# A change to a kernel

A Trainium2 kernel in raw Bass. Each change is traced through the code before it is run; then its result is given, and at the end why.

## The inputs

From the reference program:

~~~python
D_MODEL = 1024
BATCH = 1
SEQ = 256
DEPTH = 2
CHUNK = 64
N_MIXERS = 2
N_LAYERS_A = (DEPTH + N_MIXERS - 1) // N_MIXERS
N_LAYERS_B = DEPTH // N_MIXERS
CONV_A_WIDTH = 31
CONV_B_WIDTH = 3
N_GROUPS = 4
EXPERTS_PER_GROUP = 8
N_EXPERTS = N_GROUPS * EXPERTS_PER_GROUP
TOP_K = 2
D_EXPERT = D_MODEL // 2
ROUTE_BLOCK = 128
ALPHA = (2.0 * DEPTH) ** 0.25
BETA = (8.0 * DEPTH) ** -0.25
LN_EPS = 1e-5
HEAD_DIM = 64
ROPE_THETA = 10000.0
A_HEADS = 8
A_CONFIGS = ((128, 1), (512, 4), (2048, 16))
B_HEADS = 8
B_KV_HEADS = 2
B_WINDOW = 128
C_HEADS = 8
IDX_HEADS = 8
IDX_DIM = 64
TOPK_MAX = 256
QUERY_BLOCK = 128
BAND_BLOCK = 128
D_FF = 2816
DN_ALPHA = (2 * DEPTH) ** 0.25
DN_BETA = (8 * DEPTH) ** -0.25
A_W = A_HEADS * HEAD_DIM
B_QW = B_HEADS * HEAD_DIM
B_KW = B_KV_HEADS * HEAD_DIM
C_W = C_HEADS * HEAD_DIM
D_IN = sum(IN_SIZES)
_drawn_inputs = setup_inputs
def setup_inputs(seed=0):
    out = dict(first_inputs(seed))
    for name, value in second_inputs(seed + 1).items():
        if name != "x":
            out[name + "_2"] = value
    return out
def setup_inputs(seed=0):
    import zlib
    import numpy as np
    out = dict(_drawn_inputs(seed))
    spreads = {}
    factors = {'a_b_in': 6.142,
     'a_b_dw': 4.054,
     'a_ln_g': 15.743,
     'a_ln_b': 15.8,
     'a_b_out': 8.837,
     'r_b_group': 11.284,
     'r_b_expert': 7.376,
     'sink_b_2': 23.839,
     'mix_ln_b': 2.694,
     'ffn_ln_g': 2.783,
     'ffn_ln_b': 2.968}
    for name, (base, spread) in spreads.items():
        noise = np.random.default_rng([zlib.crc32(name.encode()), seed]).standard_normal(out[name].shape)
        drawn = base * np.exp(spread * noise) if base else spread * noise
        out[name] = __import__('jax').numpy.asarray(drawn.astype(out[name].dtype))
    for name, factor in factors.items():
        out[name] = (out[name] * factor).astype(out[name].dtype)
    return out
~~~

## The kernel

This version passes the check below. Parts that the changes do not touch are left out, as marked.

~~~python
from collections import namedtuple
from contextlib import ExitStack
import numpy as np
import concourse.bass as bass
from concourse import mybir
F32 = mybir.dt.float32
F32R = mybir.dt.float32r
U32 = mybir.dt.uint32
I32 = mybir.dt.int32
ALU = mybir.AluOpType
ACT = mybir.ActivationFunctionType
AX = mybir.AxisListType.X
P = 128
T = 256
D = 1024
KC = 8
# ... lines 17 to 19 left out
DEPTH = 2
ALPHA = (2.0 * DEPTH) ** 0.25
EPS = 1e-5
NEG = -1e30
GONE = -3e38
CW = 31
SLOT = 2048
NSLOT = 6
AREA = 13312
UNITS = 3
AHEAD = 2
SEG = ((0, 128), (128, 384))
C_ID, C_INV, C_SAME, C_PERM, C_MA, C_MB, C_MC, C_IO, C_IG, C_TRI, C_I5 = 0, 128, 129, 161, 289, 673, 1057, 1441, 1473, 1505, 1633
# ... lines 33 to 39 stand in the diff
TWO_PI = 2.0 * np.pi
SHM, SCM, GM, SHF, SCF, GF = range(6)
Unit = namedtuple("Unit", "piece cut shape low")
# ... lines 43 to 96 left out
    def mark(self, name, *label, by=1):
        if name not in self.sems:
            self.sems[name] = self.make(name)
        assert self.owner.setdefault(name, self.now) == self.now, (name, label)
        self.count[name] = self.count.get(name, 0) + by
        if self.blank:
            self.value[name, label] = self.count[name]
        assert self.value[name, label] >= self.count[name], (name, label)
        return self.sems[name], by
    def at(self, name, *label):
        if self.blank and (name, label) not in self.value:
            return None, 1
        assert self.value[name, label] > 0
        return self.sems[name], self.value[name, label]
# ... lines 111 to 185 left out
def program(nc, I, out):
    with ExitStack() as ctx:
        def sb(name, shape, dt=F32):
            return ctx.enter_context(nc.sbuf_tensor(name, shape, dt))
        sig = Signals(lambda name: ctx.enter_context(nc.semaphore(name)))
        mark, at = sig.mark, sig.at
        const = sb("const", [P, NCONST])
        ident = const[:, C_ID:C_ID + P]
        perm = const[:, C_PERM:C_PERM + P]
        tri = const[:, C_TRI:C_TRI + P]
        i5 = const[:, C_I5:C_I5 + 512]
        ones = sb("ones", [P, P])
        ring = sb("ring", [P, NSLOT, SLOT])
        xa = sb("xa", [P, 2, D])
        vv = sb("vv", [P, 2, D])
        hh = sb("hh", [P, KC, T], F32R)
        hl = sb("hl", [P, KC, T], F32R)
# ... lines 203 to 209 stand in the diff
        gb = sb("gb", [P, D])
        lnp = sb("lnp", [P, 2, D])
        cos = sb("cos", [P, T])
        sin = sb("sin", [P, T])
# ... lines 214 to 220 left out
        sink = sb("sink", [P, 2, 8, 2])
        sinkr = sb("sinkr", [P, 16])
        YB = [ctx.enter_context(nc.psum_tensor(f"y{i}", [P, 512], F32)) for i in range(4)]
        WB = [ctx.enter_context(nc.psum_tensor(f"w{i}", [P, 512], F32)) for i in range(4)]
        def area(off, *shape):
            return area_of(arena, off, *shape)
# ... lines 227 to 234 left out
        var, rsd = small[:, 212:214], small[:, 214:216]
        uA = area(0, KC, 288)
# ... lines 237 to 262 stand in the diff
        sc = area(144, 2, 8)
        ef = area(160, 2, 32)
        oh_ = area(224, 2, 2, 32)
# ... lines 266 to 269 left out
        sg = area(488, 4, 4)
# ... lines 271 to 274 left out
        Cg = area(8960, 2, 2, 512)
        hd = ht[:, 2, :, :]
        he = ht[:, 3, :, :].rearrange("p a (b c s) -> p a b c s", b=2, c=2)
        ye = area(11008, 2, 2, 512)
        ct = ht[:, 1, :, :]
        tmpc = ht[:, 0, :, :].rearrange("p a b -> p (a b)")
# ... lines 281 to 310 left out
        pieces, units, first = [], [], {}
        wanted = []
        def block(src, k, n):
# ... lines 314 to 319 stand in the diff
            want_unit((name, c0), src[:, c0:c0 + n], KC, n, lambda w: w[:, :, q * P:(q + 1) * P], (KC, P), low)
        def want_row(name, src, k, low="v"):
            j, q = divmod(k, 2)
# ... lines 323 to 344 left out
        def want_hybrid(key, l):
# ... lines 346 to 382 left out
            for k in range(KC):
                want_row((key, "out"), I["w_out_2"][l], k)
        for kc in range(KC):
# ... lines 386 to 394 stand in the diff
            want_ada(1, 0, kc)
        want_stage("a_out")
# ... lines 397 to 415 left out
        piece_of, unit_list = {}, [w for w in wanted if w[0] == "unit"]
        fenced = []
        n_seen = 0
        for w in wanted:
            if w[0] == "fence":
                fenced.append(n_seen)
            n_seen += w[0] == "unit"
# ... lines 423 to 429 stand in the diff
                pieces[piece_of[key]]["units"].append(i)
                units.append(Unit(piece_of[key], lambda r, cut=cut, view=view: cut(view(r)), shape, low))
        n_seen = 0
        for w in wanted:
# ... lines 434 to 438 left out
            elif w[0] == "ada":
                _, l, cb, kc = w
# ... lines 441 to 469 left out
        for l in range(DEPTH):
            y_of[f"n{l}0"], y_of[f"n{l}1"], y_of[f"n{l}2"] = ("f1", l), (("hy", l), "out"), ("f2", l)
        ln_src = {"mix0": (I["mix_ln_g"][0:1, :], I["mix_ln_b"][0:1, :]), "ffn0": (I["ffn_ln_g"][0:1, :], I["ffn_ln_b"][0:1, :]),
                  "mix1": (I["mix_ln_g"][1:2, :], I["mix_ln_b"][1:2, :]), "ffn1": (I["ffn_ln_g"][1:2, :], I["ffn_ln_b"][1:2, :])}
# ... lines 474 to 485 stand in the diff
            return at("h_hi_s" if u % 2 == 0 else "h_hi_v", n, u)
        def lo_done(n, u):
            return at("h_lo_g" if u % 2 == 0 else "h_lo_v", n, u)
        def sync_engine(sp):
            def late(l):
                sp.wait_ge(*at("late_blocks", l))
                any_ = sp.value_load(blk_n[0:1, 0:1], min_val=0, max_val=1)
                with sp.If(any_ != 0):
                    sp.drain().then_inc(late_all[l], 1)
                    sp.wait_ge(late_all[l], 5)
                    with sp.Fori(0, 3) as r:
                        with sp.Fori(0, E) as x:
                            here = sp.value_load(blk_n[0:1, bass.ds(r * E + x + 1, 1)], min_val=0, max_val=1)
                            with sp.If(here != 0):
                                for h in range(4):
                                    dst = ring[:, h, :].rearrange("p (k u n) -> p k u n", k=2, u=2)
                                    for q, nm in enumerate(("e_w_gate", "e_w_up")):
                                        src = I[nm][l].rearrange("e (h k p) n -> p h e k n", h=4, p=P)[:, h, bass.ds(x, 1), :, :]
# ... lines 504 to 542 left out
        def tensor_engine(pe):
            def ada(l, cb, kc):
                n = piece_of["ada", l, cb, kc]
                if kc == 0:
                    if (l, cb) == (0, 0):
# ... lines 548 to 568 stand in the diff
                for h in range(2):
                    for q in range(4):
                        c = 8 * (GM if which == 0 else GF) + 4 * h + q
                        ins = pe.matmul(banks[h][:, q * P:(q + 1) * P], mcol[:, l, c:c + 1].to_broadcast([P, P]), ident, start=True, stop=True)
                    ins.then_inc(*mark("gate_rows", l, which, h))
# ... lines 574 to 604 left out
            def out_rows(key, started=False):
                i0 = first[key]
                for k in range(KC):
                    if k < KC - 3:
                        pe.wait_ge(*low_done(i0 + k))
                        pe.wait_ge(*at("z_hi", key, k))
                        pe.wait_ge(*at("z_lo", key, k))
                        row(key, k, KC, i0 + k, hh[:, k, :], hl[:, k, :], 0, started)
                        row(key, k, KC, i0 + k, hh[:, k, :], hl[:, k, :], 1, started).then_inc(*mark("w_used", i0 + k))
                for t in range(2):
                    for k in range(KC - 3, KC):
                        if t == 0:
                            pe.wait_ge(*low_done(i0 + k))
                            pe.wait_ge(*at("z_hi", key, k))
                            pe.wait_ge(*at("z_lo", key, k))
                        ins = row(key, k, KC, i0 + k, hh[:, k, :], hl[:, k, :], t, started)
                        if t == 1:
                            ins.then_inc(*mark("w_used", i0 + k))
                        elif k == KC - 1:
                            ins.then_inc(*mark("y_half", key))
            def mixer_a():
                i0 = first["a"]
                def conv(f):
                    n = f - CONV_V
# ... lines 629 to 643 stand in the diff
                        pe.wait_ge(*at("conv_v", CW - 1, f))
# ... lines 645 to 649 left out
                for f in range(KC):
                    b = WB[f % 2]
                    if f >= 2:
# ... lines 653 to 695 stand in the diff
                    b = WB[2 * f % 4]
# ... lines 697 to 1073 left out
            ada_turn(0, 0)
            pe.wait_ge(*at("ones", 0))
            mixer_a()
# ... lines 1077 to 1082 stand in the diff
            mixer_b()
            spread(1, 0, WB[0:2])
            pe.wait_ge(*at("gate_wide", 1, 0, 1))
# ... lines 1086 to 1110 left out
        def weight_lows(e, who, upto):
            while made[who] < upto:
                i = made[who]
                made[who] += 1
                u = units[i]
                if u.low == who:
                    hi, lo = halves(i)
                    e.wait_ge(*at("w_high", i))
                    e.tensor_tensor(shaped(lo, u.shape), u.cut(ring[:, u.piece % NSLOT, :]), shaped(hi, u.shape).bitcast(F32),
                                    ALU.subtract).then_inc(*mark("w_low_" + who, i))
# ... lines 1121 to 1127 stand in the diff
            def spread(l, which, banks):
                for h in range(2):
                    ve.wait_ge(*at("gate_rows", l, which, h))
                    ve.tensor_scalar(gb[:, h * 512:(h + 1) * 512], WB[banks[h]][:, :], 1.0, None, ALU.add).then_inc(
                        *mark("gate_wide", l, which, h))
# ... lines 1133 to 1178 left out
            def norm(n, gate, prime):
                key = y_of[n]
                nx = norms.index(n) - 1
                def half(t, h):
                    y = YB[2 * t + h]
                    v = vv[:, t, h * 512:(h + 1) * 512]
                    xs = xa[:, t, h * 512:(h + 1) * 512]
                    if (t, h) == (0, 0):
# ... lines 1187 to 1193 stand in the diff
                            ve.wait_ge(*at("gate_wide", int(n[3]), 0, 1))
# ... lines 1195 to 1230 left out
            def mixer_a():
                todo = []
                def add_tap(j, f):
# ... lines 1234 to 1239 left out
                    else:
                        ve.wait_ge(*at("conv_v", j - 1, f))
                        ve.scalar_tensor_tensor(accA[:, f, :], uA[:, f, j:j + T], dw[:, j, f:f + 1], accA[:, f, :], ALU.mult, ALU.add).then_inc(
                            *mark("conv_v", j, f))
                i0 = first["a"]
                for f in range(KC):
                    weight_lows(ve, "v", i0 + 2 * f + 4)
# ... lines 1247 to 1261 stand in the diff
                ve.wait_ge(*at("a_sum", 0))
                for f in range(KC):
                    ve.scalar_tensor_tensor(accA[:, f, :], WB[0][:, 0:T], -1.0 / D, accA[:, f, :], ALU.mult, ALU.add).then_inc(
# ... lines 1265 to 1281 stand in the diff
                magic = 1.5 * 2.0 ** 23
                ve.wait_ge(*at("angle", 1))
                ve.tensor_scalar(kq, red, float(np.float32(1 / TWO_PI)), magic, ALU.mult, ALU.add).then_inc(*mark("angle", 2))
                ve.wait_ge(*at("angle", 2))
                ve.tensor_scalar(kq, kq, -magic, None, ALU.add).then_inc(*mark("angle", 3))
                for i, cst in enumerate(split_const(TWO_PI, 4, 10)):
                    ve.wait_ge(*at("angle", 3 + i))
                    ve.scalar_tensor_tensor(red, kq, -cst, red, ALU.mult, ALU.add).then_inc(*mark("angle", 4 + i))
                ve.wait_ge(*at("angle", 7))
                ve.tensor_scalar(red, red, float(np.float32(3.1415925)), float(np.float32(-3.1415925)), ALU.min, ALU.max).then_inc(
                    *mark("angle", 8))
                ve.wait_ge(*at("sines", 1))
# ... lines 1294 to 1302 stand in the diff
                    weight_lows(ve, "v", i0 + 3 * f + 5)
# ... lines 1304 to 1319 left out
            def moe(l, n):
# ... lines 1321 to 1327 left out
                def both(name, make, after=None):
# ... lines 1329 to 1334 left out
                        make(t).then_inc(*mark("route_v", l, name, t))
# ... lines 1336 to 1346 stand in the diff
                ve.wait_ge(*at("logits_turned", l))
# ... lines 1348 to 1384 left out
                def choose(g):
# ... lines 1386 to 1389 left out
                    for t in range(2):
                        ve.tensor_scalar(Sg[:, u, t, :], i5, sg[:, g, 2 * t:2 * t + 1], None, ALU.is_equal).then_inc(
                            *mark("chosen", l, g, t))
# ... lines 1393 to 1412 stand in the diff
                        v(("all", r), lambda: ve.tensor_tensor(slot_all[:, :], slot_all[:, :], jk[:, 0, 0:4], ALU.add))
# ... lines 1414 to 1420 left out
                def gathered(g, kc):
                    u = g % 2
                    ve.wait_ge(*at("gathered", l, g, kc))
                    if g >= 2 and kc == 1:
                        ve.wait_ge(*at("ring_read", piece_of["up", l, 8 * (g - 2) + 7, 3]))
                    ve.tensor_scalar(xg[:, u, kc, :], bank_of(("gather", g, kc)), ab[:, 0, kc:kc + 1], ab[:, 1, kc:kc + 1], ALU.mult,
                                     ALU.add).then_inc(*mark("xg_v", l, g, kc))
                order = moe_banks()
                def bank_of(what):
                    return WB[order.index(what) % 4][:, :]
# ... lines 1431 to 1439 stand in the diff
                    if e_ < E:
# ... lines 1441 to 1453 left out
                    if e_ < E:
# ... lines 1455 to 1459 left out
                        ve.tensor_copy(he[:, i, :, :, :].rearrange("p c h s -> p (c h s)"), b[:, 0:T]).then_inc(*mark("he", l, e_))
                        g = e_ // 8 + 1
                        if g < 4 and e_ % 2:
# ... lines 1463 to 1468 stand in the diff
                    late(l)
# ... lines 1470 to 1678 left out
            def branch_last(key, br):
                n = first[key]
                for s in projs:
                    if s[0] == "branch" and s[1:] == (br, 1, 1):
                        return n
# ... lines 1684 to 1689 stand in the diff
                ve.tensor_tensor(cw4[a], const[:, C_SAME:C_SAME + 32].unsqueeze(1).to_broadcast([P, GROUPS, 32]),
                                 dw4[:, a, :].unsqueeze(2).to_broadcast([P, GROUPS, 32]), ALU.mult).then_inc(*mark("cw4", a))
# ... lines 1692 to 1744 left out
        def scalar_engine(ac):
            def to_feature(n):
                def affine(u):
                    ac.wait_ge(*at("x_turned", n, u))
                    ac.wait_ge(*at("ab", n, 1))
                    for q in range(2):
                        f = 2 * u + q
                        ins = ac.activation(ht[:, u, q, :], WB[u][:, q * T:(q + 1) * T], ACT.Identity, bias=ab[:, 1, f:f + 1],
                                            scale=ab[:, 0, f:f + 1])
# ... lines 1754 to 1764 left out
            def z_high(key, k, dst, src, *ready):
                ac.wait_ge(*at(*ready))
                ac.copy(dst, src).then_inc(*mark("z_hi", key, k))
            def ada_row(l, cb):
# ... lines 1769 to 1787 stand in the diff
                    weight_highs(ac, i0 + 2 * f + 4)
                    if f >= 4:
                        ac.wait_ge(*at("a_u", f - 4))
# ... lines 1791 to 1818 stand in the diff
                    ac.activation(sqA[:, f, :], accA[:, f, :], ACT.Silu, bias=col("a_ln_b", f), scale=col("a_ln_g", f)).then_inc(
                        *mark("a_z", f))
# ... lines 1821 to 1826 stand in the diff
            def mixer_b():
                i0 = first["b"]
# ... lines 1829 to 1844 left out
            def moe(l, n):
# ... lines 1846 to 1848 left out
                def gathered(g, kc):
                    u = g % 2
                    ac.wait_ge(*at("gathered", l, g, kc))
                    if g >= 2 and kc == 0:
# ... lines 1853 to 1864 stand in the diff
                        *mark("route_s", l, "gsum", t))
                for t in range(2):
                    ac.wait_ge(*at("route_v", l, "eneg", t))
                    ac.activation(sc[:, t, 3:4], m8[:, t, 1, 1:2], ACT.Exp, bias=sc[:, t, 0:1]).then_inc(*mark("route_s", l, "e2", t))
# ... lines 1869 to 1873 left out
                for e_ in range(E + 3):
# ... lines 1875 to 1889 left out
                    if e_ < E:
                        if e_ % 2 == 0:
# ... lines 1892 to 1895 left out
                            ac.copy(ct[:, i, :], bank_of(("weights", e_ // 2))[:, 0:T]).then_inc(*mark("ct", l, e_ // 2))
# ... lines 1897 to 1903 stand in the diff
            def late(l):
# ... lines 1905 to 2017 left out
                    n += 2 if s[0] == "va" else 1
# ... lines 2019 to 2029 stand in the diff
            to_feature("ffn0")
# ... lines 2031 to 2048 left out
        def pool_engine(po):
# ... lines 2050 to 2061 left out
            def new_x(n):
                for t in range(1 if n == last_norm else 2):
# ... lines 2064 to 2066 left out
                    po.tensor_tensor(xa[:, t, :], vv[:, t, :], lnp[:, 0, :], ALU.mult).then_inc(*mark("x_new", n, t, 0))
                    po.wait_ge(*at("x_new", n, t, 0))
                    po.tensor_tensor(xa[:, t, :], xa[:, t, :], lnp[:, 1, :], ALU.add).then_inc(*mark("x_new", n, t))
            def z_low(key, k, lo, src, hi):
# ... lines 2071 to 2093 stand in the diff
            def late(l):
                po.wait_ge(*at("late_blocks", l))
# ... lines 2096 to 2142 left out
            po.memset(ones[:, :], 1.0).then_inc(*mark("ones", 0))
            po.memset(nhalf, -0.5).then_inc(*mark("ones", 1))
# ... lines 2145 to 2151 stand in the diff
                po.dma_start(wr[:, l, :, 0:4], I["r_w_group"][l].rearrange("(k p) n -> p k n", p=P)).then_inc(*mark("in_more", 0, by=16))
                po.dma_start(wr[:, l, :, 4:36], I["r_w_expert"][l].rearrange("(k p) n -> p k n", p=P)).then_inc(*mark("in_more", 0, by=16))
            po.dma_start(sinkr[:, :], I["sink_b_2"].rearrange("l h -> (l h)").unsqueeze(0).to_broadcast([P, 16])).then_inc(
# ... lines 2155 to 2185 left out
        late_pe, late_ve, late_ac, late_dma, late_in, late_step = [
            ctx.enter_context(nc.semaphore("late_" + name)) for name in ("pe", "ve", "ac", "dma", "in", "step")]
# ... lines 2188 to 2232 left out
    for name, a in (("consts", constants()), ("vecs", by_columns(inputs)), ("taps", taps(inputs))):
# ... lines 2234 to 2240 left out
~~~

## The check

Each version is built for the chip and then run in the instruction-level simulator with its race detector on. The run must end, and the outputs must be finite and agree with the reference within bounds. A version can fail by a data race, a semaphore race, a deadlock, NaN or inf, wrong values, a read of memory that it has not written, or a refusal by the build. The simulator fills memory that was never written with NaN and refuses most reads of bytes that still belong to an earlier tile.

## Change 1, to the kernel above

~~~diff
--- before.py
+++ after.py
@@ -33,7 +33,8 @@
 NFIRST = 161
 NCONST = 2145
 CAP = 64
-CONV_V = 3
+CONV_V = 2
+SHIFTED = 4
 CONV_P = KC - CONV_V
 GROUPS = 4 * CONV_P
 UW = 284
@@ -203,7 +204,6 @@
         ht = sb("ht", [P, 4, 2, T])
         wsp = sb("wsp", [P, UNITS, 2, 1024], F32R)
         zsp = sb("zsp", [P, 4, 2, T], F32R)
-        bout = sb("bout", [1, D])
         vecs = sb("vecs", [P, NVEC])
         mcol = sb("mcol", [P, 2, 48])
         ab = sb("ab", [P, 4, KC])
@@ -237,26 +237,25 @@
         sqA = area(0, KC, T)
         tmpA = area(2304, 4, T)
         accA = area(3328, KC, T)
-        ang, kq, red = area(4608, T), area(4864, T), area(5120, T)
-        u4 = area(5376, CONV_P, 4, UW)
-        tap = area(11056, CW * CONV_V + 8 * GROUPS)
+        u4 = area(5376, SHIFTED, 4, UW)
+        ang, kq, red, posi = area(5376, T), area(5632, T), area(5888, T), area(6144, T).bitcast(I32)
+        tap = area(12224, CW * CONV_V + 8 * GROUPS)
         dw = tap[:, 0:CW * CONV_V].rearrange("p (j f) -> p j f", j=CW)
         dw4 = tap[:, CW * CONV_V:].rearrange("p (a g) -> p a g", a=8)
-        posi = area(11312, T).bitcast(I32)
-        cw4 = []
-        for tile, n in ((vv, 3), (lnp, 3)):
-            cw4 += [tile[:, :, :].rearrange("p a b -> p (a b)")[:, 640 * q:640 * q + 640].rearrange("p (g i) -> p g i", g=GROUPS)
-                    for q in range(n)]
-        cw4.append(gb[:, 0:640].rearrange("p (g i) -> p g i", g=GROUPS))
-        cw4.append(area(11824, GROUPS, 32))
-        mrow = area(12464, 512)
-        cact = area(12976, KC, 32)
+        cw_flat = [tile[:, :, :].rearrange("p a b -> p (a b)")[:, 768 * q:768 * q + 768] for tile in (vv, lnp) for q in range(2)]
+        cw_flat += [gb[:, 0:768]] + [area(9920 + 768 * q, 768) for q in range(3)]
+        cw4 = [a.rearrange("p (g i) -> p g i", g=GROUPS) for a in cw_flat]
+        mrow = area(12480, 512)
+        cact = area(12992, KC, 32)
+        bias_rows = ht[:, 0:2, :, :].rearrange("p a b t -> p (a b t)")
+        bias_gated = ht[:, 2:4, :, :].rearrange("p a b t -> p (a b t)")
         uB = area(0, KC, 2 + T)
         gbB = area(2304, KC, T)
         zB = area(4352, KC, T)
         tmpB = area(6400, 4, T)
         hid = area(0, 4, T)
-        vh, vl = [a[:, :, :].rearrange("p k t -> p (k t)").rearrange("p (t d) -> p t d", t=2) for a in (hh, hl)]
+        vh = zsp[:, :, :, :].rearrange("p a b t -> p (a b t)").rearrange("p (t d) -> p t d", t=2)
+        vl = wsp[:, 0:2, 1, :]
         lg = area(0, 2, 40)
         m8 = area(80, 2, 2, 8)
         ix = area(112, 2, 2, 8).bitcast(U32)
@@ -314,6 +313,10 @@
             def view(r):
                 return r[:, 0:k * n].rearrange("p (k n) -> p k n", k=k)
             return [(view, src.rearrange("(k p) n -> p k n", p=P))], view
+        def want_pair(f, u):
+            view = [lambda r, u=u: r.rearrange("p (k u n) -> p k u n", k=KC, u=2)[:, :, u, :] for u in range(2)]
+            src = [(view[v], I["a_w_in"][0][:, D * v + P * f:D * v + P * f + P].rearrange("(k p) n -> p k n", p=P)) for v in range(2)]
+            wanted.append(("unit", ("a_in", f), src, 0, 0, view[u], (KC, P), "v"))
         def want_unit(key, src, k, n, cut, shape, low="v"):
             wanted.append(("unit", key, src, k, n, cut, shape, low))
         def want_cols(name, src, c0, q, low="v", n=256):
@@ -386,9 +389,8 @@
             want_ada(0, 0, kc)
         want_stage("a")
         for f in range(KC):
-            j, q = divmod(f, 2)
-            want_cols("a_in", I["a_w_in"][0], 256 * j, q)
-            want_cols("a_in", I["a_w_in"][0], D + 256 * j, q)
+            want_pair(f, 0)
+            want_pair(f, 1)
             for s in (2 * f, 2 * f + 1):
                 want_ada(0, 1 + s // 8, s % 8)
         for kc in range(KC):
@@ -423,7 +425,7 @@
         def load_units(upto, seen):
             for i in range(len(units), min([upto] + [x for x in fenced if x > seen] + [len(unit_list)])):
                 _, key, src, k, n, cut, shape, low = unit_list[i]
-                parts, view = block(src, k, n)
+                parts, view = block(src, k, n) if k else (src, lambda r: r)
                 if key not in piece_of:
                     piece_of[key] = len(pieces)
                     pieces.append({"parts": parts, "units": []})
@@ -474,12 +476,19 @@
         for l in range(DEPTH):
             for j in range(3):
                 ln_src[f"n{l}{j}"] = (I["ln_g_2"][l, j:j + 1, :], I["ln_b_2"][l, j:j + 1, :])
-        ln_before = {piece_of["ada", 1, 1, 0]: "mix0", piece_of["up", 0, 2, 0]: "ffn0", units[first["b"]].piece + 4: "mix1",
-                     piece_of["up", 1, 2, 0]: "ffn1"}
+        ln_before = {piece_of["ada", 1, 1, 0]: "mix0", piece_of["up", 0, 16, 0]: "ffn0", units[first["b"]].piece + 4: "mix1",
+                     piece_of["up", 1, 16, 0]: "ffn1"}
         for l in range(DEPTH):
             for key, name in ((("f1", l), f"n{l}0"), (("hy", l), f"n{l}1"), (("f2", l), f"n{l}2")):
                 ln_before[units[first[key]].piece + 11] = name
         last_norm = norms[-1]
+        def ada_sum(l, cb):
+            return WB[1] if (l, cb) == (1, 0) else YB[0]
+        def ada_cols(l, cb):
+            return WB[1] if (l, cb) == (1, 0) else YB[1]
+        def shift_last(copy, r, g):
+            f = KC - 1
+            return copy(u4[32 * r:32 * r + 32, (f - CONV_V) % SHIFTED, g, :], uA[32 * g:32 * g + 32, f, r:r + UW])
         def low_done(i):
             return at("w_low_v" if units[i].low == "v" else "w_low_g", i)
         def hi_done(n, u):
@@ -548,21 +557,21 @@
                         pe.wait_ge(*at("act_c", 0))
                     elif (l, cb) == (1, 1):
                         pe.wait_ge(*at("norm_v", "mix0", "gated", 0, 1))
+                    elif (l, cb) == (1, 0):
+                        pe.wait_ge(*at("a_u", KC - 1))
                     else:
-                        pe.wait_ge(*at("ada_row", *((l, cb - 1) if cb else (0, 2))))
+                        pe.wait_ge(*at("ada_row", l, cb - 1))
                 pe.wait_ge(*at(f"ring{n % NSLOT}", n))
                 for g in range(4):
-                    ins = pe.matmul(YB[0][32 * g:32 * g + 32, :], cact[:, kc, :], ring[:, n % NSLOT, g * 512:(g + 1) * 512],
+                    ins = pe.matmul(ada_sum(l, cb)[32 * g:32 * g + 32, :], cact[:, kc, :], ring[:, n % NSLOT, g * 512:(g + 1) * 512],
                                     start=kc == 0, stop=kc == KC - 1)
                 ins.then_inc(*mark("ring_read", n))
             def ada_turn(l, cb):
                 pe.wait_ge(*at("ada_row", l, cb))
                 if cb:
                     pe.wait_ge(*at("ada_col", l, cb - 1))
-                elif l:
-                    pe.wait_ge(*at("ada_col", 0, 2))
                 for j in range(4):
-                    ins = pe.transpose(YB[1][:, j * P:(j + 1) * P], mrow[:, j * P:(j + 1) * P], ident)
+                    ins = pe.transpose(ada_cols(l, cb)[:, j * P:(j + 1) * P], mrow[:, j * P:(j + 1) * P], ident)
                 ins.then_inc(*mark("ada_turned", l, cb))
             def spread(l, which, banks):
                 pe.wait_ge(*at("ada_col", l, 1 + which))
@@ -629,15 +638,18 @@
                     o = WB[2 + n % 2]
                     if n >= 2:
                         pe.wait_ge(*at("conv_s", f - 2))
-                    last = f + 1 if f in (3, 5) else f
-                    pe.wait_ge(*at(f"in_u4_s{last}", 0))
-                    pe.wait_ge(*at(f"in_u4_g{last}", 0))
+                    if f == KC - 1:
+                        pe.wait_ge(*at("shifted_v", 0))
+                        pe.wait_ge(*at("shifted_s", 0))
+                    else:
+                        pe.wait_ge(*at(f"in_u4_s{f}", 0))
+                        pe.wait_ge(*at(f"in_u4_g{f}", 0))
                     if n == 0:
                         pe.wait_ge(*at("cw4", 7))
                     for a in range(8):
                         for g in range(4):
-                            ins = pe.matmul(o[32 * g:32 * g + 32, 0:T], cw4[a][:, 4 * n + g, :], u4[:, n, g, 4 * a:4 * a + T], start=a == 0,
-                                            stop=a == 7)
+                            ins = pe.matmul(o[32 * g:32 * g + 32, 0:T], cw4[a][:, 4 * n + g, :], u4[:, n % SHIFTED, g, 4 * a:4 * a + T],
+                                            start=a == 0, stop=a == 7)
                     ins.then_inc(*mark("conv", f))
                 def add_up(f):
                     if f < CONV_V:
@@ -653,43 +665,39 @@
                         pe.wait_ge(*at("a_u", f - 2))
                     proj(b[:, 0:T], i0 + 2 * f, "x", f == 0)
                     proj(b[:, T:2 * T], i0 + 2 * f + 1, "x", False)
-                    if f == 4:
+                    if f == 5:
                         ada_turn(0, 1)
                     for s in (2 * f, 2 * f + 1):
                         ada(0, 1 + s // 8, s % 8)
-                    if f == 6:
-                        conv(3)
-                        conv(4)
-                conv(5)
+                    if f >= CONV_V + 2:
+                        conv(f - 2)
+                conv(KC - 2)
                 ada_turn(0, 2)
-                conv(6)
-                for kc in range(3):
+                for kc in range(2):
                     ada(1, 0, kc)
-                pe.wait_ge(*at("a_u", KC - 1))
-                for f in range(5):
+                for f in range(KC - 2):
                     add_up(f)
-                conv(7)
-                for f in range(5, KC):
+                conv(KC - 1)
+                for f in range(KC - 2, KC):
                     add_up(f)
-                for kc in range(3, KC):
+                for kc in range(2, 4):
                     ada(1, 0, kc)
-                spread(0, 0, WB[2:4])
                 for f in range(KC):
                     pe.wait_ge(*at("a_sq", f))
                     for t in range(2):
-                        ins = pe.matmul((WB[1], YB[2])[t][:, 0:1], sqA[:, f, t * P:(t + 1) * P], ones[:, 0:1], start=f == 0, stop=f == KC - 1)
+                        ins = pe.matmul(WB[2 + t][:, 0:1], sqA[:, f, t * P:(t + 1) * P], ones[:, 0:1], start=f == 0, stop=f == KC - 1)
                 ins.then_inc(*mark("a_sq_sum", 0))
-                ada_turn(1, 0)
-                pe.wait_ge(*at("in_more", 0))
-                pe.wait_ge(*at("ada_col", 1, 0))
-                for t in range(2):
-                    for h in range(2):
-                        pe.matmul(YB[2 * t + h][:, :], ones[0:1, :], bout[:, h * 512:(h + 1) * 512], start=True, stop=False)
+                for kc in range(4, 6):
+                    ada(1, 0, kc)
                 pe.wait_ge(*at("a_rsd", 0))
                 for t in range(2):
                     ins = pe.matmul(WB[0][:, t * P:(t + 1) * P], rsd[:, t:t + 1].to_broadcast([P, P]), ident, start=True, stop=True)
                 ins.then_inc(*mark("a_rsd_rows", 0))
-                out_rows("a_out", started=True)
+                spread(0, 0, WB[2:4])
+                for kc in range(6, KC):
+                    ada(1, 0, kc)
+                out_rows("a_out")
+                ada_turn(1, 0)
             def mixer_b():
                 i0 = first["b"]
                 for f in range(KC):
@@ -1077,6 +1085,7 @@
             for kc in range(6):
                 ada(1, 1, kc)
             pe.wait_ge(*at("gate_wide", 0, 0, 1))
+            pe.wait_ge(*at("ada_col", 1, 0))
             to_feature("mix0", vv)
             moe(0, "mix0")
             to_feature("ffn0", vv)
@@ -1121,7 +1130,7 @@
         def vector_engine(ve):
             def ada_col(l, cb):
                 ve.wait_ge(*at("ada_turned", l, cb))
-                src = YB[1][:, :].rearrange("p (j g r) -> p j g r", j=4, g=4)[:, :, :, 0]
+                src = ada_cols(l, cb)[:, :].rearrange("p (j g r) -> p j g r", j=4, g=4)[:, :, :, 0]
                 dst = mcol[:, l, cb * 16:(cb + 1) * 16].rearrange("p (g j) -> p j g", g=4)
                 ve.tensor_tensor(dst, src, colr("ada_b", 48 * l + 16 * cb, 16).rearrange("p (g j) -> p j g", g=4), ALU.add).then_inc(
                     *mark("ada_col", l, cb))
@@ -1187,7 +1196,7 @@
                         if nx >= 0:
                             ve.wait_ge(*at("x_new", norms[nx], 1))
                         else:
-                            ve.wait_ge(*at("x_scaled", 0))
+                            ve.wait_ge(*at("bias_v", 2))
                         if n == "ffn0" or n == "ffn1":
                             ve.wait_ge(*at("gate_wide", int(n[3]), 1, 1))
                         elif gate is None:
@@ -1247,15 +1256,20 @@
                     ve.wait_ge(*at("a_sig", f))
                     ve.scalar_tensor_tensor(uA[:, f, 30:30 + T], WB[f % 2][:, 0:T], col("a_b_in", f), tmpA[:, f % 4, :], ALU.add,
                                             ALU.mult).then_inc(*mark("a_u", f))
-                    if f == 0:
-                        rotary_tables()
-                    if f == 5:
+                    if f == 6:
                         ada_col(0, 1)
                     if f < CONV_V:
                         todo.extend((j, f) for j in range(CW))
-                    for j, g in todo[:10]:
+                    if f == KC - 1:
+                        ve.wait_ge(*at("a_u", f))
+                        ve.wait_ge(*at("conv", f - SHIFTED))
+                        for r in range(4):
+                            for g in range(2):
+                                ins = shift_last(ve.tensor_copy, r, g)
+                        ins.then_inc(*mark("shifted_v", 0))
+                    for j, g in todo[:8]:
                         add_tap(j, g)
-                    del todo[:10]
+                    del todo[:8]
                 for j, g in todo:
                     add_tap(j, g)
                 ada_col(0, 2)
@@ -1265,17 +1279,27 @@
                         *mark("a_mid", f))
                 ve.wait_ge(*at("a_sq_sum", 0))
                 for t in range(2):
-                    ve.tensor_scalar(var[:, t:t + 1], (WB[1], YB[2])[t][:, 0:1], 1.0 / D, EPS, ALU.mult, ALU.add).then_inc(*mark("a_var", t))
-                ada_col(1, 0)
+                    ve.tensor_scalar(var[:, t:t + 1], WB[2 + t][:, 0:1], 1.0 / D, EPS, ALU.mult, ALU.add).then_inc(*mark("a_var", t))
                 ve.wait_ge(*at("a_rsd_rows", 0))
                 for f in range(KC):
                     ve.tensor_tensor(accA[:, f, :], accA[:, f, :], WB[0][:, 0:T], ALU.mult).then_inc(*mark("a_unit", f))
                 for k in range(KC):
+                    weight_lows(ve, "v", first["a_out"] + min(k + AHEAD + 1, KC))
+                    if k == 1:
+                        spread(0, 0, (2, 3))
                     if k == 2:
-                        spread(0, 0, (2, 3))
-                    weight_lows(ve, "v", first["a_out"] + min(k + AHEAD + 1, KC))
+                        ve.wait_ge(*at("in_bias", 0))
+                        ve.wait_ge(*at("gate_wide", 0, 0, 1))
+                        ve.tensor_tensor(bias_gated, bias_rows, gb[:, :], ALU.mult).then_inc(*mark("bias_v", 0))
+                    if k == 3:
+                        ve.wait_ge(*at("x_scaled", 0))
+                        ve.wait_ge(*at("bias_v", 0))
+                        for t in range(2):
+                            ve.tensor_tensor(xa[:, t, :], xa[:, t, :], bias_gated, ALU.add).then_inc(*mark("bias_v", 1 + t))
+                ada_col(1, 0)
             def rotary_tables():
                 ve.wait_ge(*at("in_pos", 0))
+                ve.wait_ge(*at("in_const", 0))
                 ve.tensor_copy(ang, posi).then_inc(*mark("angle", 0))
                 ve.wait_ge(*at("angle", 0))
                 ve.tensor_scalar(red, ang, const[:, C_INV:C_INV + 1], None, ALU.mult).then_inc(*mark("angle", 1))
@@ -1294,9 +1318,6 @@
                 ve.tensor_tensor(cos[:, :], cos[:, :], cos[:, :], ALU.mult).then_inc(*mark("angle", 9))
                 ve.wait_ge(*at("angle", 9))
                 ve.tensor_scalar(cos[:, :], cos[:, :], -2.0, 1.0, ALU.mult, ALU.add).then_inc(*mark("angle", 10))
-                ve.wait_ge(*at("in_more", 0))
-                ve.tensor_copy(sink[:, :, :, 0], sinkr[:, :].rearrange("p (l h) -> p l h", l=2)).then_inc(*mark("angle", 11))
-                ve.tensor_copy(sink[:, :, :, 1], sinkr[:, :].rearrange("p (l h) -> p l h", l=2)).then_inc(*mark("angle", 12))
             def mixer_b():
                 i0 = first["b"]
                 for f in range(KC):
@@ -1336,11 +1357,17 @@
                     prior[0] = t_tok[1]
                 if l == 0:
                     ve.wait_ge(*at("in_rest", 0))
+                    ve.wait_ge(*at("in_more", 0))
+                    for i in range(2):
+                        ve.tensor_copy(sink[:, :, :, i], sinkr[:, :].rearrange("p (l h) -> p l h", l=2)).then_inc(*mark("sinks", i))
                 ve.wait_ge(*at("w_used", first["a_out" if l == 0 else "b_out"] + KC - 1))
                 ve.tensor_copy(wrh[:, :, 0:36], wr[:, l, :, :]).then_inc(*mark("route_w", l, "hi"))
                 ve.wait_ge(*at("route_w", l, "hi"))
                 ve.tensor_tensor(wrl[:, :, 0:36], wr[:, l, :, :], wrh[:, :, 0:36].bitcast(F32), ALU.subtract).then_inc(
                     *mark("route_w", l))
+                for t in range(2):
+                    ve.wait_ge(*at("v_hi", l, t))
+                    ve.tensor_tensor(vl[:, t, :], vv[:, t, :], vh[:, t, :].bitcast(F32), ALU.subtract).then_inc(*mark("v_lo", l, t))
                 ve.wait_ge(*at("logits", l))
                 ve.tensor_copy(lgt, WB[0][0:36, 0:T]).then_inc(*mark("route_v", l, "lgt"))
                 ve.memset(lg[:, :, 4:8], NEG).then_inc(*mark("route_v", l, "pad"))
@@ -1393,20 +1420,24 @@
                         ve.wait_ge(*at("chosen", l, g, t))
                         ve.scalar_tensor_tensor(Sg[:, u, t, :], i5, sg[:, g, 2 * t + 1:2 * t + 2], Sg[:, u, t, :].bitcast(F32),
                                                 ALU.is_equal, ALU.add).then_inc(*mark("chosen", l, g))
-                    if g >= 2:
+                def weigh(g, t):
+                    u = g % 2
+                    if g >= 2 and t == 0:
                         ve.wait_ge(*at("ct_turned", l, 4 * (g - 2) + 3))
-                    for t in range(2):
-                        ve.tensor_scalar(Cg[:, u, t, :], i5, sg[:, g, 2 * t:2 * t + 1], sc[:, t, 5:6], ALU.is_equal, ALU.mult).then_inc(
-                            *mark("weighed", l, g, t, 0))
-                        if t == 1:
-                            ve.wait_ge(*at("weighed", l, g, 0, 2))
-                        ve.tensor_scalar(tmpc, i5, sg[:, g, 2 * t + 1:2 * t + 2], sc[:, t, 6:7], ALU.is_equal, ALU.mult).then_inc(
-                            *mark("weighed", l, g, t, 1))
-                        ve.wait_ge(*at("weighed", l, g, t, 1))
-                        ve.tensor_tensor(Cg[:, u, t, :], Cg[:, u, t, :], tmpc, ALU.add).then_inc(*mark("weighed", l, g, t, 2))
+                    ve.tensor_scalar(Cg[:, u, t, :], i5, sg[:, g, 2 * t:2 * t + 1], sc[:, t, 5:6], ALU.is_equal, ALU.mult).then_inc(
+                        *mark("weighed", l, g, t, 0))
+                    if t == 1:
+                        ve.wait_ge(*at("weighed", l, g, 0, 2))
+                    elif g:
+                        ve.wait_ge(*at("weighed", l, g - 1, 1, 2))
+                    ve.tensor_scalar(tmpc, i5, sg[:, g, 2 * t + 1:2 * t + 2], sc[:, t, 6:7], ALU.is_equal, ALU.mult).then_inc(
+                        *mark("weighed", l, g, t, 1))
+                    ve.wait_ge(*at("weighed", l, g, t, 1))
+                    ve.tensor_tensor(Cg[:, u, t, :], Cg[:, u, t, :], tmpc, ALU.add).then_inc(*mark("weighed", l, g, t, 2))
                 def other_slots():
                     for g in range(1, 4):
                         v((f"sg{g}",), lambda: ve.tensor_scalar(sg[:, g, :], sg[:, 0, :], -512.0 * g, None, ALU.add))
+                def many_tokens():
                     v(("all",), lambda: ve.tensor_copy(slot_all[:, :], slot))
                     for r in range(1, 4):
                         v(("over", r), lambda: ve.tensor_scalar(jk[:, 0, 0:4], rk, float(CAP * r), float(CAP * (E - 1)), ALU.is_ge, ALU.mult))
@@ -1431,9 +1462,13 @@
                 if l == 0:
                     ada_col(1, 1)
                 choose(0)
-                for kc in range(1, KC, 2):
-                    gathered(0, kc)
+                weigh(0, 0)
+                gathered(0, 1)
+                weigh(0, 1)
+                gathered(0, 3)
                 other_slots()
+                gathered(0, 5)
+                gathered(0, 7)
                 choose(1)
                 spread(l, 1, [order.index(("gate", h)) % 4 for h in range(2)])
                 for e_ in range(E + 3):
@@ -1463,6 +1498,12 @@
                             gathered(g, e_ % 8)
                         if e_ % 8 == 7 and g + 1 < 4:
                             choose(g + 1)
+                            weigh(g + 1, 0)
+                            weigh(g + 1, 1)
+                        if e_ in (2, 3):
+                            weigh(1, e_ - 2)
+                        if e_ == 4:
+                            many_tokens()
                         if l == 0 and e_ == 1:
                             ada_col(1, 2)
                 if not sig.blank:
@@ -1684,6 +1725,7 @@
                     n += 2 if s[0] == "va" else 1
             ve.wait_ge(*at("silu_c", 0))
             ve.tensor_copy(cact, ca.unsqueeze(2).to_broadcast([P, KC, 32])).then_inc(*mark("act_c", 0))
+            rotary_tables()
             ve.wait_ge(*at("in_taps", 0))
             ve.wait_ge(*at("in_const", 0))
             for a in range(8):
@@ -1769,19 +1811,22 @@
                 ac.wait_ge(*at("ring_read", piece_of["ada", l, cb, KC - 1]))
                 if (l, cb) != (0, 0):
                     ac.wait_ge(*at("ada_turned", *((l, cb - 1) if cb else (0, 2))))
-                ac.copy(mrow, YB[0][:, :]).then_inc(*mark("ada_row", l, cb))
+                ac.copy(mrow, ada_sum(l, cb)[:, :]).then_inc(*mark("ada_row", l, cb))
             def mixer_a():
                 i0 = first["a"]
-                def shift(f0, f1):
-                    ac.wait_ge(*at("a_u", f1 - 1))
+                def shift(f):
+                    n = f - CONV_V
+                    ac.wait_ge(*at("a_u", f))
+                    if n >= SHIFTED:
+                        ac.wait_ge(*at("conv", f - SHIFTED))
+                    if f == CONV_V:
+                        ac.wait_ge(*at("angle", 8))
                     for r in range(2):
                         for g in range(4):
-                            ac.dma_start(u4[32 * r:32 * r + 32, f0 - CONV_V:f1 - CONV_V, g, :],
-                                         uA[32 * g:32 * g + 32, f0:f1, r:r + UW]).then_inc(*mark(f"in_u4_s{f1 - 1}", 0, by=16))
+                            ac.dma_start(u4[32 * r:32 * r + 32, n % SHIFTED, g, :], uA[32 * g:32 * g + 32, f, r:r + UW]).then_inc(
+                                *mark(f"in_u4_s{f}", 0, by=16))
                 def conv_out(f):
                     ac.wait_ge(*at("conv", f))
-                    if f == 5:
-                        ac.wait_ge(*at("angle", 10))
                     ac.activation(accA[:, f, :], WB[2 + (f - CONV_V) % 2][:, 0:T], ACT.Identity, bias=col("a_b_dw", f)).then_inc(
                         *mark("conv_s", f))
                 for f in range(KC):
@@ -1791,28 +1836,31 @@
                     ac.wait_ge(*at("w_used", i0 + 2 * f + 1))
                     ac.activation(tmpA[:, f % 4, :], WB[f % 2][:, T:2 * T], ACT.Sigmoid, bias=col("a_b_in", 8 + f)).then_inc(
                         *mark("a_sig", f))
-                    if f == 0:
-                        ac.wait_ge(*at("angle", 8))
-                        ac.activation(sin[:, :], red, ACT.Sin).then_inc(*mark("sines", 0))
-                        ac.activation(cos[:, :], red, ACT.Sin, scale=0.5).then_inc(*mark("sines", 1))
+                    if f == 1:
+                        ac.activation(xa[:, :, :], xa[:, :, :], ACT.Copy, scale=ALPHA).then_inc(*mark("x_scaled", 0))
+                        ac.dma_start(const[:, NFIRST:], I["consts"][:, NFIRST:]).then_inc(*mark("in_rest", 0, by=16))
                     if f == 4:
                         ada_row(0, 1)
-                        shift(3, 5)
-                    if f == 6:
-                        shift(5, 7)
-                        conv_out(3)
-                        conv_out(4)
-                    if f == 7:
-                        shift(7, 8)
+                    if CONV_V <= f < KC - 1:
+                        shift(f)
+                    if f == KC - 1:
+                        ac.wait_ge(*at("a_u", f))
+                        ac.wait_ge(*at("conv", f - SHIFTED))
+                        for r in range(4):
+                            for g in range(2, 4):
+                                ins = shift_last(ac.copy, r, g)
+                        ins.then_inc(*mark("shifted_s", 0))
+                    if f >= CONV_V + 3:
+                        conv_out(f - 3)
+                conv_out(KC - 3)
                 ada_row(0, 2)
-                for f in range(5, KC):
-                    conv_out(f)
+                conv_out(KC - 2)
+                conv_out(KC - 1)
                 for f in range(KC):
                     ac.wait_ge(*at("a_mid", f))
                     if f == 0:
                         ac.wait_ge(*at("a_sum", 0))
                     ac.activation(sqA[:, f, :], accA[:, f, :], ACT.Square).then_inc(*mark("a_sq", f))
-                ada_row(1, 0)
                 ac.wait_ge(*at("a_sq_sum", 0))
                 for f in range(KC):
                     ac.wait_ge(*at("a_unit", f))
@@ -1821,6 +1869,8 @@
                     z_high("a_out", f, hh[:, f, :], sqA[:, f, :], "a_z", f)
                     if f >= 2:
                         weight_highs(ac, first["a_out"] + f + 1)
+                    if f == 5:
+                        ada_row(1, 0)
             def weight_out(key):
                 for k in range(KC):
                     weight_highs(ac, first[key] + min(k + AHEAD + 1, KC))
@@ -1853,12 +1903,11 @@
                         ac.wait_ge(*at("ring_read", piece_of["up", l, 8 * (g - 2) + 7, 3]))
                     ac.activation(xg[:, u, kc, :], bank_of(("gather", g, kc)), ACT.Identity, bias=ab[:, 1, kc:kc + 1],
                                   scale=ab[:, 0, kc:kc + 1]).then_inc(*mark("xg_s", l, g, kc))
-                if l == 0:
-                    ada_row(1, 1)
-                ac.wait_ge(*at("logits", l))
                 for t in range(2):
                     ac.wait_ge(*at("norm_v", n, "scale", t))
                     ac.copy(vh[:, t, :], vv[:, t, :]).then_inc(*mark("v_hi", l, t))
+                if l == 0:
+                    ada_row(1, 1)
                 for t in range(2):
                     ac.wait_ge(*at("route_v", l, "gneg", t))
                     ac.activation(ef[:, t, 0:4], lg[:, t, 0:4], ACT.Exp, bias=sc[:, t, 7:8], accum_out=sc[:, t, 1:2]).then_inc(
@@ -1897,7 +1946,7 @@
                         g = e_ // 8 + 1
                         if g < 4 and e_ % 2 == 0:
                             gathered(g, e_ % 8)
-                    if e_ == 6:
+                    if e_ == 24:
                         scale_ln(f"ffn{l}")
                 if not sig.blank:
                     late(l)
@@ -2019,11 +2068,11 @@
             ac.dma_start(xa[:, :, :], I["x"][0].rearrange("(t p) d -> p t d", p=P)).then_inc(*mark("in_x", 0, by=16))
             ac.wait_ge(*at("in_vecs", 0))
             ac.activation(ca, colr("c", 0, 8), ACT.Silu).then_inc(*mark("silu_c", 0))
+            ac.wait_ge(*at("angle", 8))
+            ac.activation(sin[:, :], red, ACT.Sin).then_inc(*mark("sines", 0))
+            ac.activation(cos[:, :], red, ACT.Sin, scale=0.5).then_inc(*mark("sines", 1))
             ada_row(0, 0)
             to_feature("x")
-            ac.wait_ge(*at("x_turned", "x", 3))
-            ac.activation(xa[:, :, :], xa[:, :, :], ACT.Copy, scale=ALPHA).then_inc(*mark("x_scaled", 0))
-            ac.dma_start(const[:, NFIRST:], I["consts"][:, NFIRST:]).then_inc(*mark("in_rest", 0, by=16))
             mixer_a()
             to_feature("mix0")
             moe(0, "mix0")
@@ -2071,23 +2120,28 @@
                 po.wait_ge(*at("z_hi", key, k))
                 po.tensor_tensor(lo, src, hi.bitcast(F32), ALU.subtract).then_inc(*mark("z_lo", key, k))
             def mixer_a():
-                def shift(f0, f1):
-                    po.wait_ge(*at("a_u", f1 - 1))
+                def shift(f):
+                    n = f - CONV_V
+                    po.wait_ge(*at("a_u", f))
+                    if n >= SHIFTED:
+                        po.wait_ge(*at("conv", f - SHIFTED))
+                    if f == CONV_V:
+                        po.wait_ge(*at("sines", 1))
                     for r in range(2, 4):
                         for g in range(4):
-                            po.dma_start(u4[32 * r:32 * r + 32, f0 - CONV_V:f1 - CONV_V, g, :],
-                                         uA[32 * g:32 * g + 32, f0:f1, r:r + UW]).then_inc(*mark(f"in_u4_g{f1 - 1}", 0, by=16))
-                shift(3, 5)
-                shift(5, 7)
-                shift(7, 8)
+                            po.dma_start(u4[32 * r:32 * r + 32, n % SHIFTED, g, :], uA[32 * g:32 * g + 32, f, r:r + UW]).then_inc(
+                                *mark(f"in_u4_g{f}", 0, by=16))
+                po.wait_ge(*at("h_lo_v", "x", 3))
+                po.wait_ge(*at("h_lo_g", "x", 2))
+                po.dma_start(bias_rows, I["a_b_out"].to_broadcast([P, D])).then_inc(*mark("in_bias", 0, by=16))
+                for f in range(CONV_V, KC - 1):
+                    shift(f)
                 po.wait_ge(*at("a_var", 1))
                 po.tensor_tensor(rsd, var, nhalf.to_broadcast([P, 2]), ALU.pow).then_inc(*mark("a_rsd", 0))
                 for f in range(KC):
                     z_low("a_out", f, hl[:, f, :], sqA[:, f, :], hh[:, f, :])
             def moe(l, n):
-                for t in range(2):
-                    po.wait_ge(*at("v_hi", l, t))
-                    po.tensor_tensor(vl[:, t, :], vv[:, t, :], vh[:, t, :].bitcast(F32), ALU.subtract).then_inc(*mark("v_lo", l, t))
+                po.wait_ge(*at("he", l, 8))
                 new_x("mix0" if l == 0 else "mix1")
                 if not sig.blank:
                     late(l)
@@ -2145,7 +2199,6 @@
             po.memset(uA[:, :, 0:30], 0.0).then_inc(*mark("a_pad", 0))
             po.memset(uA[:, :, 30 + T:], 0.0).then_inc(*mark("a_pad", 1))
             po.dma_start(posi, I["positions_2"].to_broadcast([P, T])).then_inc(*mark("in_pos", 0, by=16))
-            po.dma_start(bout[:, :], I["a_b_out"]).then_inc(*mark("in_more", 0, by=16))
             for l in range(2):
                 po.dma_start(rb[:, l, 0:4], I["r_b_group"][l:l + 1, :]).then_inc(*mark("in_more", 0, by=16))
                 po.dma_start(rb[:, l, 4:36], I["r_b_expert"][l:l + 1, :]).then_inc(*mark("in_more", 0, by=16))
~~~

### Trace

1. The hunks, in the diff's order:
   - Constants: `CONV_V` 3→2, so `CONV_P` is 6 and `GROUPS` 24; `SHIFTED` is 4.
   - SBUF: `bout` goes. `u4` becomes four slots; `ang/kq/red/posi`, `tap`, `cw4`, `mrow`, `cact` move; `bias_rows/bias_gated` alias `ht`; `vh/vl` move to `zsp/wsp`.
   - Loads: `want_pair`, `load_units` with k=0, later `ln_before` keys.
   - PE: `ada(1,0)` moves to WB[1], conv order changes, a_sq sums go to WB[2:4], the bias matmuls go.
   - VE: rotary early, `shift_last`, bias added into `xa`, sinks copied in moe, `v_lo`, split `weigh`, `many_tokens`.
   - ACT: one-f shifts, `conv_out(f-3)`, early sines, `v_hi` before logits.
   - Pool: bias DMA, one-f shifts, a wait on `he` 8 before `new_x`.

2. Arena. `accA` is 3328..5376. `u4` is 5376 + 4·4·284 = 9920. Three cw4 areas of 768 reach 12224. `tap` holds 31·2 + 8·24 = 254, ending at 12478. `mrow` is 12480..12992 and `cact` 12992..13248, under 13312. `vv` and `lnp` each hold 2·768 = 1536 of 2048, and `gb` holds 768 of 1024. That makes 4+1+3 = 8 views of 24·32 = 768. Nothing overlaps here.

3. Do the angle tables collide with `u4` slot 0 (5376..6512)? Pool waits `sines` 1 before its first shift; ACT issued the sines after `angle` 8, so every reader and writer of `red`, `kq` and `posi` is done. ACT's own DMA may not rely on its issue order. It waits `a_u` 2, however, and VE waited `sines` 1 inside `rotary_tables`, which now precedes every `a_u`. The reads of `red` are therefore ordered.

4. `want_pair`. The comprehension binds its own u, and `view[u]` outside uses the argument. Each view is [P,8,128] of a 2048-word slot; both units share key `("a_in", f)`. From a_in(1) on, pieces run a_in(f), ada, ada, a_in(f+1), so from a_in(3) on a_in(f+1) takes the slot of a_in(f-1), six back. At loop f the highs and lows run up to unit 2f+4, that is pair f+1; pair f-1 was converted at f-2. Unit 2f+3 needs `w_used` of unit 2f, which PE can issue. No cycle appears.

5. Conv ring. PE runs conv(2) at f=4, conv(3) at 5, conv(4) at 6, conv(5) at 7, then conv(6), conv(7).
   - conv(4) waits `conv_s` 2, given by ACT at f=5. conv(5) waits `conv_s` 3, given at f=6. conv(6) waits `conv_s` 4, given at f=7.
   - shift(6), n=4, slot 0, waits conv(2). The last, n=5, slot 1, waits conv(3).
   - ACT at f=7 needs conv(3) and conv(4), both issued before PE's final pair completes its own conv(5).
   
   The waits advance in order.

6. `shift_last`. Reads span r..r+284, at most 287 of 288 columns. Blocks begin on multiples of 32 partitions with one input. VE covers g 0,1 and ACT g 2,3 for four r each, so all 128 partitions and four g are written. PE waits both final increments. The pad columns are memset by Pool; whether the hidden first tap waits `a_pad` is in left-out lines, but taps at f=0 read the left pad too.

7. ADA cycle. ada_row(0,1) at ACT f=4 needs the s=7 piece, read at PE f=3; PE's first ada(0,2) at f=4 waits that row. ada_turn(0,1) runs at PE f=5, ada_col(0,1) at VE f=6. ada_row(0,2) follows conv_out(5), and PE's turn follows conv(6), which does not need that row. This closes.

8. WB[1] for ada(1,0). Its first matmul waits `a_u` 7, the last reader of WB[1]; `a_u` itself followed `a_sig`. Sums use WB[0], squares WB[2:4], rsd rows WB[0]. ada_row(1,0) reads WB[1], the turn waits that, and `ada_col` 1,0 is waited before `to_feature("mix0")` reuses WB[1]. Spread writes WB[2:4] only after `a_rsd`, which follows `a_var`. Bank sharing is ordered.

9. YB[0] and YB[1] at `out_rows`, now that the `ada_col(1,0)` wait is gone: ACT's read of YB[0] for row (0,2) precedes ada_turn(0,2). VE's ada_col(0,2) precedes `a_mid` in VE's queue, and PE waits `a_sq`, built on it. The Trainium skill, in "TensorE: Matmul & The Clock Gate", calls the VE queue strict FIFO. Both banks are free.

10. Could VE's spread deadlock against the weight ring? a_out piece 1 takes ada(1,0,2)'s slot, piece 2 takes (1,0,3)'s; PE reads both before the squares. VE at k=1 needs the high of unit 3, hence `w_used` of unit 0. PE reaches row 0 after its spread and ada 6,7, none of which needs VE's spread. ACT's ada_row(1,0) at f=5 itself waits only for ada(1,0,7) and the turn (0,2), both issued by PE before `out_rows`. No cycle.

11. Bias. Pool waits `h_lo_v` 3 and `h_lo_g` 2 before the DMA into `ht[:,0:2]`; VE writes `ht[:,2:4]` after `in_bias`. `gb` holds 1+gate, so xa = ALPHA·x + (1+gate)·bias, matching (1+gate)·(y+bias)+ALPHA·x. `norm` waits `bias_v` 2. ACT's scaling at f=1 follows `w_used`, later than the x transposes on PE. The values agree.

12. `in_more`. PE loses its direct wait, and `rb` and `wr` still arrive under it. VE now waits `in_more` before `route_w`, so anything PE does after `route_w` is covered. Whether PE reads `rb` before that is in lines left out. Likewise `wrh` may lie in `wsp` beside `vl`, and a sink reader may name an old `angle` label; their lines are left out.

13. `vh/vl`. `vh` fills 2048 words of `zsp`; `vl` takes two 1024-word low halves of `wsp`, written after VE waited `w_used` of the last output unit. ACT issues `v_hi` after `to_feature`, so VE's wait inside routing can be met. Later low halves come after `logits` and the gathers.

14. weigh(1) at e=2,3 precedes its first use at expert 8; `tmpc` rewrites wait the previous add into `Cg`: `weighed` 0,2 of the same group for t=1, 1,2 of the group before for t=0. Pool's `new_x` waits `he` 8; the lnp reload precedes up 16 and does not block expert 8; ACT scales it at 24. The inner lines of `many_tokens` are partly hidden.

15. Weighing: every printed dependency closes, with residual risk only in unseen readers of `rb`, sinks and the `wsp` neighbours. The riskiest new access is the DMA over `red` in `u4` slot 0, closed by `ve.wait_ge(*at("sines", 1))` before `a_u` and by Pool's own wait. The forecast is that the version passes.

Verdict before the run: it passes the check (chance of passing: 73 in 100).

### Result

The version passed the check. It also gave the right result on a Trainium2 chip.

## Why change 1 passed

A near version deadlocked:

~~~text
DeadlockException: Deadlock detected!
simulate(): machine quiescent with 18 timeline(s) still parked — deadlock:
  core 0 I-120: parked on SemWait { wait: SyncWait { sync_type: semaphore, id: 123, ant_name: Some("ring_read"), wait_mode: sem_ge_imm, wait_value: Some(17), wait_reg: None }, receive_overhead_ns: 0 }
  core 0 I-18019: parked on SemWait { wait: SyncWait { sync_type: semaphore, id: 197, ant_name: Some("w_high"), wait_mode: sem_ge_imm, wait_value: Some(14), wait_reg: None }, receive_overhead_ns: 7 }
[cut]
~~~

From that version to this one:

~~~diff
--- before.py
+++ after.py
@@ -1840,4 +1840,6 @@
                         ac.activation(xa[:, :, :], xa[:, :, :], ACT.Copy, scale=ALPHA).then_inc(*mark("x_scaled", 0))
                         ac.dma_start(const[:, NFIRST:], I["consts"][:, NFIRST:]).then_inc(*mark("in_rest", 0, by=16))
+                    if f == 4:
+                        ada_row(0, 1)
                     if CONV_V <= f < KC - 1:
                         shift(f)
@@ -1849,6 +1851,4 @@
                                 ins = shift_last(ac.copy, r, g)
                         ins.then_inc(*mark("shifted_s", 0))
-                    if f == 5:
-                        ada_row(0, 1)
                     if f >= CONV_V + 3:
                         conv_out(f - 3)
~~~

The easiest place to break is the hand-off of the `YB[0]` sums between PE and ACT. At f = 4 PE runs s = 8 and 9. `ada(0, 2, 0)` must first pass `pe.wait_ge(*at("ada_row", l, cb - 1))`, the row (0, 1). ACT gives that row with `if f == 4: ada_row(0, 1)`, whose own waits are for the piece for s = 7, read by PE at f = 3, and for an earlier turn. What ACT awaits ahead of it in trip 4, such as `w_used` for unit 9, needs PE's projections of trip 4 at most, and PE issues those before `ada(0, 2, 0)`. PE can therefore go on to f = 5.

The near version called `ada_row(0, 1)` in trip f = 5. Before that call ACT must pass `w_used` for unit 11 and, in `shift(5)`, `a_u` 5. Both need PE's projections of trip 5, and PE still stands in trip 4 waiting for the row. That is a cycle on every schedule.

The message fits. Eight pieces of (0, 0) and eight of (0, 1) make `ring_read` 16, so 17 is `ada(0, 2, 0)`, the read that never comes. `w_high` 14 is the target of trip 5, `i0 + 2 * f + 4` with `i0` 0. It likely waits for unit 10, since `UNITS` is 3; the printed message names neither waiting engine. The rule comes from the code: a wait must not depend on work queued behind it.

The trace in hindsight. The forecast was right. Step 7 decided it: it puts the row at ACT f = 4, its last input at PE f = 3 and the PE wait at f = 4, exactly the order that the near version broke. Step 5 supplies the conv ring, which the same ACT loop must also satisfy. 

Steps 12 and 14 left doubts resting on left-out lines: readers of `rb` and of the sinks, the place of `wrh`, and the inside of `many_tokens`. Step 13 stated the order of the later low halves flatly, although the lines that would show it are left out too. The pass shows that none of these failed in the check's run. Step 6 likewise left the first tap's wait on `a_pad` unseen.

To carry over. When a hand-off in a software-pipelined loop moves by a trip, compare the trip in which the consumer engine first waits for it with the trip whose results the producer engine must await before giving it. A producer that first needs the consumer's next trip deadlocks.
